# A change to a kernel

A Trainium2 kernel in raw Bass. Each change is traced through the code before it is run; then its result is given, and at the end why.

## The inputs

From the reference program:

~~~python
D_MODEL = 1024
BATCH = 1
SEQ = 512
DEPTH = 2
CHUNK = 64
MEM_LEN = 256
EPS = 1e-6
NEG_INF = -1e30
A_Q_HEADS = 8
A_KV_HEADS = 2
A_HEAD_DIM = 64
A_WINDOW = 128
A_WIN_CHUNKS = A_WINDOW // CHUNK
A_WIDTH = A_Q_HEADS * A_HEAD_DIM
B_HEADS = 4
B_KEY_DIM = 128
B_VAL_DIM = 128
B_WIDTH = B_HEADS * B_VAL_DIM
ROT_BASE = 10000.0
C_WIDTH = D_MODEL
C_CONV = 3
X_HEADS = 4
X_HEAD_DIM = D_MODEL // X_HEADS
EVEN_SPLITS = (A_WIDTH,
               A_KV_HEADS * A_HEAD_DIM,
               A_KV_HEADS * A_HEAD_DIM,
               A_WIDTH,
               B_HEADS * B_KEY_DIM,
               B_HEADS * B_KEY_DIM,
               B_WIDTH,
               B_WIDTH)
EVEN_IN = sum(EVEN_SPLITS)
EVEN_SPLIT_POINTS = tuple(int(p) for p in np.cumsum(EVEN_SPLITS)[:-1])
MIX_WIDTH = A_WIDTH + B_WIDTH
ODD_IN = 4 * C_WIDTH
N_EVEN = (DEPTH + 1) // 2
N_ODD = DEPTH // 2
DEPTH_2 = 1
POOL_WINDOWS = (2, 4, 8, 16)
POOL_GROUPS = 4
POOL_GROUP_DIM = D_MODEL // 8
MLA_HEADS = 8
def setup_inputs(seed=0):
    out = dict(first_inputs(seed))
    for name, value in second_inputs(seed + 1).items():
        if name != "x":
            out[name + "_2"] = value
    return out
def setup_inputs(seed=0):
    import zlib
    import numpy as np
    out = dict(_drawn_inputs(seed))
    spreads = {}
    factors = {'e_norm': 3.01,
     'e_sink': 64.0,
     'o_norm': 2.917,
     'o_conv_b': 3.846,
     'c_norm': 8.0,
     'c_mem_norm': 8.0,
     'gate_b_2': 6.28,
     'q_norm_g_2': 5.214,
     'kv_norm_g_2': 5.827,
     'mem_norm_g_2': 8.0,
     'b_router_group_2': 64.0,
     'b_router_expert_2': 31.384,
     'pool_scale_2': 8.0,
     'ffn_norm_g_2': 4.813}
    for name, (base, spread) in spreads.items():
        noise = np.random.default_rng([zlib.crc32(name.encode()), seed]).standard_normal(out[name].shape)
        drawn = base * np.exp(spread * noise) if base else spread * noise
        out[name] = __import__('jax').numpy.asarray(drawn.astype(out[name].dtype))
    for name, factor in factors.items():
        out[name] = (out[name] * factor).astype(out[name].dtype)
    return out
~~~

## The kernel

This version passes the check below. Parts that the changes do not touch are left out, as marked.

~~~python
from contextlib import ExitStack
import numpy as np
import concourse.bass as bass
from concourse import mybir
F32 = mybir.dt.float32
F32R = mybir.dt.float32r
I32 = mybir.dt.int32
ALU = mybir.AluOpType
ACT = mybir.ActivationFunctionType
AX = mybir.AxisListType
P = 128
T = 512
TT = T // P
D = 1024
KT = D // P
# ... lines 16 to 21 left out
BANKS = 4
# ... lines 23 to 54 left out
UNIT0, ACC0, RELEASE = {}, {}, []
_u = _a = _used = 0
for _name, _n, _accs, _ends in STREAM:
    UNIT0[_name], ACC0[_name] = _u, _a
# ... lines 59 to 82 left out
def build(nc, stream, x_in, mem_in, mem2_in, vectors, tables, decay, window, causal, pool_edge, positions, ident_in,
          router_w, router_b, iota_in, slot_in, before_in, w_gu, w_dn, out):
    ctx = ExitStack()
    with ctx:
        def sb(name, shape, dt=F32):
            return ctx.enter_context(nc.sbuf_tensor(name, shape, dt))
        def sem(name):
            return ctx.enter_context(nc.semaphore(name))
        X = sb("X", [P, KT, T])
        xa_hi = sb("xa_hi", [P, KT, T], F32R)
        xa_lo = sb("xa_lo", [P, KT, T], F32R)
        yb_hi = sb("yb_hi", [P, KT, T], F32R)
# ... lines 95 to 99 left out
        RB = sb("RB", [P, T])
# ... lines 101 to 132 left out
        G = ps("G", [P, BANKS, T])
        S = ps("S", [P, 2, T])
        TR = ps("TR", [P, T])
        O = ps("O", [P, T])
        def V(name, j):
            return vec[:, VECTORS[name][0] + j:VECTORS[name][0] + j + 1]
        def A(lo, *shape):
            n = int(np.prod(shape))
            v = arena[:, lo:lo + n]
# ... lines 142 to 152 left out
        full = sem("acc_full")
        evac = sem("acc_evacuated")
# ... lines 155 to 163 left out
        gate_done = sem("gate_done")
        y_ready = sem("y_ready")
# ... lines 166 to 169 left out
        s_exp = sem("score_exp")
        s_norm = sem("score_norm")
        t_full = sem("prob_t")
        pt_ready = sem("prob_t_ready")
        o_full = sem("o_full")
        o_free = sem("o_free")
        dve_order = sem("dve_order")
        sd_ready = sem("decayed_ready")
        sd_full = sem("decay_scores")
# ... lines 179 to 184 stand in the diff
        mem_land = [sem(f"mem_landed{i}") for i in range(3)]
        decay_land = sem("decay_landed")
        mla_land = sem("mla_tables_landed")
        edge_land = sem("edge_landed")
        pos_land = sem("positions_landed")
        consts = sem("consts")
        fm_root = sem("first_root")
        fm_mid = sem("second_sum_scaled")
# ... lines 193 to 242 left out
        YB = {}
        n = 0
        for name, k in (("swa", 4), ("ret", 4), ("conv", 8), ("pooled", 4), ("merged", 8)):
            YB[name] = n
# ... lines 247 to 249 left out
        for name, k in (("swa", 4), ("ret", 4), ("conv", 8), ("pooled", 4), ("y_pool", 4), ("merged", 8)):
# ... lines 251 to 254 left out
        for name, k in (("swa", 16), ("x0", 8), ("x1", 8), ("mla", 32), ("x2", 8)):
            SU[name] = n
            n += k
        GB = {}
        n = 0
        for name, k in (("ag", 4), ("bg", 4), ("conv", 8), ("mla", 8), ("pool", 8), ("mem", 8)):
            GB[name] = n
# ... lines 262 to 267 left out
        swaP, swaPT = A(6144, 2, T), A(7168, 2, T)
        decayT = A(1024, 4, T)
        retSD = A(6144, 4, T)
        ret_root, ret_rinv = A(3072, T), A(3584, T)
        e_gs, e_y32, e_gl = A(8192, 2, T), A(9216, 2, T), A(10240, 2, T)
# ... lines 273 to 309 left out
        before = A(10624, P)
# ... lines 311 to 313 left out
        tok_hi = xa_hi[:, :, :].rearrange("p (t a) c -> p t (a c)", t=TT)
        tok_lo = xa_lo[:, :, :].rearrange("p (t a) c -> p t (a c)", t=TT)
        sel = yb_hi[:, 0:4, :].rearrange("p a b -> p (a b)")[:, 0:TT * 2 * P].rearrange("p (t s) -> p t s", t=TT)
        wsel = U[:, 6:8, :].rearrange("p a b -> p (a b)").rearrange("p (t s) -> p t s", t=TT)
        sel_t = [yb_hi[:, 4 + i, :] for i in range(2)]
# ... lines 319 to 323 left out
        silu_g = [RB[:, 0:2 * P], RB[:, 2 * P:4 * P]]
        pair_bank = (O, TR)
        def at(u):
            return u % 4
        def score(u, lo, hi):
            first = ACC0["e_ag"] + u // TT if u < SU["x0"] else 0
            return S[:, at(u), lo:hi] if at(u) < 2 else G[:, (first + at(u)) % BANKS, lo:hi]
        def prob(probs, u, lo, hi):
            return probs[:, at(u), lo:hi] if at(u) < 2 else sq[:, at(u) - 2, lo:hi]
# ... lines 333 to 339 stand in the diff
        @block.sync
        def _(sp):
            sp.dma_start(vec[:, :], vectors).then_inc(vec_land, 16)
            sp.dma_start(w_ring[:, 0, :], stream[0]).then_inc(landed[0], 16)
            for f in range(KT):
                sp.dma_start(X[:, f, :], x_in[:, f, :]).then_inc(x_land[f], 16)
            sp.dma_start(ident[:, :], ident_in).then_inc(boot, 16)
            sp.dma_start(cosT, tables[0]).then_inc(boot, 16)
# ... lines 348 to 359 left out
            sp.wait_ge(y_ready, YB["merged"] + KT)
# ... lines 361 to 364 left out
            sp.wait_ge(full, ACC0["w_out"] + KT)
# ... lines 366 to 407 left out
        def _(act):
            act.wait_ge(consts, 2)
            state = {"high": 0}
            def highs_through(n):
                while state["high"] <= min(n, UNITS_PADDED - 1):
                    m = state["high"]
                    act.wait_ge(landed[m % RING], 16 * (m // RING + 1))
                    if m >= RING:
                        kind, value = RELEASE[m - RING]
                        act.wait_ge(full if kind == "full" else used, value)
                    nc.scalar.activation(hi_ring[:, m % RING, :], w_ring[:, m % RING, :], ACT.Copy).then_inc(high, 1)
                    state["high"] += 1
            def unit_done(name, i):
                highs_through(UNIT0[name] + i + RING)
# ... lines 422 to 431 left out
            def norm_root(name, width):
                i, _, _, n, w, _ = NB[name]
                act.wait_ge(col_full, i + 1)
                nc.scalar.activation(root[:, 0:w // P], O[:, 0:w // P], ACT.Sqrt, bias=eps[:, :],
# ... lines 436 to 454 left out
            def high_of(ready, src, dst):
                act.wait_ge(*ready)
                nc.scalar.activation(dst, src, ACT.Copy).then_inc(y_high, 1)
            def gate(acc, g, logits, result, func, bias=0.0):
                act.wait_ge(evac, acc + 1)
                nc.scalar.activation(result[:, g % 2, :], logits[:, g % 2, :], func, bias=bias).then_inc(gate_done, 1)
            act.wait_ge(vec_land, 16)
            for f in range(KT):
                norm_tile("e", f, X[:, f, :], V("e_norm", f), xa_hi[:, f, :], (x_land[f], 16))
# ... lines 464 to 466 left out
            for name, k in (("e_aq", 4), ("e_ak", 1), ("e_bq", 4), ("e_bk", 4), ("e_av", 1), ("e_bv", 4)):
                for i in range(k):
                    unit_done(name, i)
            def swa_exp(u):
                t = u % TT
                exps(u, 2, P if t == 0 else 2 * P, 64 ** -0.5, swaP, sink=True)
            def swa_copy(u):
                w = 256 if u % TT == 0 else 512
                copy_t(u, swaPT[:, u % 2, 0:w], w)
            for u in range(3):
# ... lines 477 to 484 stand in the diff
                if u == 14:
# ... lines 486 to 491 stand in the diff
                act.wait_ge(rsum, h + 1)
                nc.scalar.activation(ret_root, ret_sums(h), ACT.Sqrt, bias=eps[:, :], scale=1.0 / P).then_inc(rroot, 1)
            def ret_high(h):
                high_of((y_ready, YB["ret"] + h + 1), e_y32[:, h % 2, :], yb_hi[:, 4 + h, :])
# ... lines 496 to 509 stand in the diff
                for f in range(KT):
                    norm_tile(name, f, raw[:, f, :], V(gain, f), mem_hi[:, f, :], (landed_sem, 16))
                unit_done(beside, 0)
                unit_done(beside, 1)
                norm_root(name, D)
                unit_done(beside, 2)
                act.wait_ge(rb_ready, NB[name][0] + 1)
            def residual(stage, norm, gain, split=True):
                for f in range(KT):
                    unit_done(stage, f)
                    norm_tile(norm, f, X[:, f, :], V(gain, f) if gain else None, xa_hi[:, f, :],
                              (evac, ACC0[stage] + f + 1))
            mem_norm("m0", Umem, mem_land[0], "m_norm0", "e_out")
            residual("e_out", "c0", "c_norm0")
            def cross(i, norm):
# ... lines 525 to 534 left out
                for u in range(8):
                    hp, t = divmod(u, TT)
# ... lines 537 to 539 left out
                    if u >= 4:
                        high_of((o_full, OB[f"x{i}"] + u - 3), x_o(u - 4), yb_hi[:, u - 4, :])
                for j in range(4, KT):
                    high_of((o_full, OB[f"x{i}"] + j + 1), x_o(j), yb_hi[:, j, :])
# ... lines 544 to 548 left out
            for f in range(KT):
                for i in range(4):
                    unit_done("conv", 4 * f + i)
                gate(ACC0["conv"] + 4 * f + 3, GB["conv"] + f, c_gl, c_gs, ACT.Silu)
                high_of((y_ready, YB["conv"] + f + 1), c_y32[:, f % 2, :], yb_hi[:, f, :])
# ... lines 554 to 559 left out
            for f in range(KT):
                unit_done("o1", f)
                act.wait_ge(evac, ACC0["o1"] + f + 1)
                nc.scalar.activation(xa_hi[:, f, :], X[:, f, :], ACT.Identity,
# ... lines 564 to 572 left out
            nc.scalar.activation(root[:, :], O[:, 0:4], ACT.Sqrt, bias=eps[:, :], scale=1.0 / D).then_inc(fm_root, 1)
# ... lines 574 to 576 left out
            for j in range(2):
                norm_tile("kvd", j, U[:, 3 + j, :], V("kv_norm", j), lat_hi[:, 3 + j, :],
                          (evac, ACC0["kvd"] + j + 1))
# ... lines 580 to 585 left out
            for j in range(3):
                unit_done("qd", j)
                norm_tile("qd", j, U[:, j, :], V("q_norm", j), lat_hi[:, j, :], (evac, ACC0["qd"] + j + 1))
            base = SU["mla"]
            for half in range(2):
                for name, k in ((f"uv{half}", 1), (f"uk{half}", 1), (f"uq{half}", 3)):
# ... lines 592 to 650 left out
            act.wait_ge(full, ACC0["g_mem"] + 16)
# ... lines 652 to 663 left out
            for i in range(2 * TT):
                act.wait_ge(tm_full, i + 1)
                t, c = divmod(i, 2)
                nc.scalar.activation(tok_hi[:, t, c * T:(c + 1) * T], G[:, i % BANKS, :], ACT.Copy).then_inc(tm_hi, 1)
# ... lines 668 to 709 left out
        def _(dve):
# ... lines 711 to 713 left out
            def note(ins):
                ins.then_inc(dve_order, 1)
                state["n"] += 1
            def settle():
                dve.wait_ge(dve_order, state["n"])
            def do(ins):
                note(ins)
                settle()
            def norm_tile(name, f, src, gain, hi, lo):
                i, base, sbase, n, w, split = NB[name]
                if split:
                    dve.wait_ge(xhi, sbase + f + 1)
                    nc.vector.scalar_tensor_tensor(lo, src, gain, hi, ALU.mult, ALU.subtract).then_inc(xlo, 1)
# ... lines 727 to 753 left out
            def take(a):
                dve.wait_ge(full, a + 1)
            def scaled(a, dst, by, w=T):
                take(a)
                nc.vector.tensor_tensor(dst, G[:, a % BANKS, 0:w], by, ALU.mult).then_inc(evac, 1)
            def by_token(a, dst, col):
                take(a)
                nc.vector.tensor_scalar(dst, G[:, a % BANKS, 0:T], col, None, ALU.mult).then_inc(evac, 1)
            def rotate_pair(a, heads, cos, sin):
# ... lines 763 to 766 left out
                nc.vector.tensor_tensor(rot4[:, 3, :], pB, cos, ALU.mult).then_inc(evac, 1)
                settle()
                dve.wait_ge(evac, a + 1)
                for e in range(2):
                    r = slice(64 * e, 64 * e + 64)
                    note(nc.vector.tensor_tensor(heads[0:64, e, :], rot4[r, 0, :], rot4[r, 1, :], ALU.subtract))
                    ins = nc.vector.tensor_tensor(heads[64:P, e, :], rot4[r, 2, :], rot4[r, 3, :], ALU.add)
                    if e == 0:
                        note(ins)
                ins.then_inc(evac, 1)
                settle()
                dve.wait_ge(evac, a + 2)
            def rotate_swapped(a, b, dst, cos, sin):
                take(b)
                note(nc.vector.tensor_tensor(sq[:, 0, :], G[:, a % BANKS, :], cos, ALU.mult))
                do(nc.vector.tensor_tensor(sq[:, 1, :], G[:, b % BANKS, :], sin, ALU.mult))
                do(nc.vector.tensor_tensor(dst, sq[:, 0, :], sq[:, 1, :], ALU.add))
            def maxima(u, heads, width, scale, mask=None, mask_at=0, sink=None):
                dve.wait_ge(s_full, u + 1)
                s = score(u, 0, heads * width).rearrange("p (h w) -> p h w", h=heads)
                if mask is not None:
                    for h in range(heads):
                        part = score(u, h * width + mask_at, (h + 1) * width)
                        note(nc.vector.tensor_tensor(part, part, mask, ALU.add))
                    settle()
# ... lines 792 to 795 left out
                else:
                    do(nc.vector.scalar_tensor_tensor(mx[:, at(u), 0:heads], mx[:, at(u), 0:heads], scale, sink,
                                                      ALU.mult, ALU.max))
                    note(nc.vector.tensor_scalar(nb[:, at(u), 0:heads], mx[:, at(u), 0:heads], -1.0, None, ALU.mult))
                    nc.vector.tensor_tensor(snk[:, at(u), 0:heads], sink, mx[:, at(u), 0:heads],
                                            ALU.subtract).then_inc(s_max, 1)
                    settle()
            def normalise(u, heads, width, probs, sink=False):
# ... lines 804 to 807 left out
                do(nc.vector.reciprocal(rcp[:, at(u), 0:heads], den[:, at(u), 0:heads]))
                for h in range(heads):
                    part = prob(probs, u, h * width, (h + 1) * width)
                    ins = nc.vector.tensor_scalar(part, part, rcp[:, at(u), h:h + 1], None, ALU.mult)
                    if h < heads - 1:
                        note(ins)
                ins.then_inc(s_norm, 1)
            yl = {"high": 0, "low": 0}
            def low_of(src, hi, lo, signal):
                yl["high"] += 1
                dve.wait_ge(y_high, yl["high"])
                nc.vector.tensor_tensor(lo, src, hi, ALU.subtract).then_inc(signal, 1)
# ... lines 820 to 822 left out
            for f in range(KT):
                norm_tile("e", f, X[:, f, :], V("e_norm", f), xa_hi[:, f, :], xa_lo[:, f, :])
            dve.wait_ge(boot, 64)
            norm_end("e", rc, RB)
            note(nc.vector.tensor_tensor(cosT, cosT, RB[:, :], ALU.mult))
            do(nc.vector.tensor_tensor(sinT, sinT, RB[:, :], ALU.mult))
            for j in range(4):
                scaled(ACC0["e_aq"] + j, aq[:, j, :], RB[:, :])
# ... lines 831 to 833 left out
            note(nc.vector.tensor_tensor(ak[0:64, 0, :], G[0:64, a % BANKS, :], RB[0:64, :], ALU.mult))
            nc.vector.tensor_tensor(ak[64:P, 1, :], G[64:P, a % BANKS, :], RB[64:P, :], ALU.mult).then_inc(evac, 1)
# ... lines 836 to 841 left out
            for t in range(TT):
                for h in range(2):
                    d = slice(64 * h, 64 * h + 64)
                    ins = nc.vector.tensor_scalar(av[:, t, h, d], G[:, a % BANKS, t * P + 64 * h:t * P + 64 * h + 64],
                                                  rc[:, t:t + 1], None, ALU.mult)
                    if (t, h) != (TT - 1, 1):
                        note(ins)
            ins.then_inc(evac, 1)
            for t in range(TT):
                by_token(ACC0["e_bv"] + t, bv[:, t, :], rc[:, t:t + 1])
            def swa_max(u):
                j, t = divmod(u, TT)
                sink = vec[:, VECTORS["sink"][0] + 2 * j:VECTORS["sink"][0] + 2 * j + 2]
                w = P if t == 0 else 2 * P
                maxima(u, 2, w, 64 ** -0.5, swa_m[:, 256 - w:256], 0, sink)
            def swa_low(j):
# ... lines 858 to 905 stand in the diff
                for f in range(KT):
                    norm_tile(name, f, raw[:, f, :], V(gain, f), mem_hi[:, f, :], mem_lo[:, f, :])
            def residual(stage, norm, gain, beside=None, also=None):
                tiles = 0
                for f in range(KT):
                    if beside and f == 2:
                        norm_cols(beside, rcm)
                    a = ACC0[stage] + f
                    take(a)
                    nc.vector.tensor_tensor(X[:, f, :], X[:, f, :], G[:, a % BANKS, :], ALU.add).then_inc(evac, 1)
# ... lines 916 to 919 left out
                    while tiles < (f if not beside or f >= 3 else 0) or f == KT - 1 and tiles < KT:
                        g = tiles
                        norm_tile(norm, g, X[:, g, :], V(gain, g) if gain else None, xa_hi[:, g, :], xa_lo[:, g, :])
# ... lines 923 to 925 left out
            residual("e_out", "c0", "c_norm0", beside="m0")
            def cross(i, norm):
                for j in range(KT):
                    scaled(ACC0[f"k{i}"] + j, xk[:, j, :], RBm[:, :], MEM)
                    if j == 0:
                        norm_end(norm, rc, RB)
# ... lines 932 to 934 left out
                for j in range(KT):
                    scaled(ACC0[f"q{i}"] + j, U[:, j, :], RB[:, :])
# ... lines 937 to 941 left out
                for u in range(8):
# ... lines 943 to 945 left out
                    if u >= 5:
                        low_of(x_o(u - 5), yb_hi[:, u - 5, :], yb_lo[:, u - 5, :], o_free)
                for j in range(3, KT):
                    low_of(x_o(j), yb_hi[:, j, :], yb_lo[:, j, :], o_free)
            cross(0, "c0")
            residual("o0", "o", "o_norm")
            norm_end("o", rc, RB)
            do(nc.vector.memset(c_z[:, 0:2], 0.0))
            for f in range(KT):
                a = ACC0["conv"] + 4 * f
                scaled(a, c_gb, RB[:, :])
                scaled(a + 1, c_gc, RB[:, :])
                scaled(a + 2, c_u, RB[:, :])
                dve.wait_ge(evac, a + 3)
# ... lines 960 to 964 left out
                g = GB["conv"] + f
                scaled(a + 3, c_gl[:, g % 2, :], RB[:, :])
                dve.wait_ge(gate_done, g + 1)
                nc.vector.tensor_tensor(c_y32[:, f % 2, :], c_cv, c_gs[:, g % 2, :], ALU.mult).then_inc(y_ready, 1)
                low_of(c_y32[:, f % 2, :], yb_hi[:, f, :], yb_lo[:, f, :], y_low)
# ... lines 970 to 974 left out
            for f in range(KT):
                take(ACC0["o1"] + f)
                nc.vector.tensor_tensor(X[:, f, :], X[:, f, :], G[:, (ACC0["o1"] + f) % BANKS, :],
                                        ALU.add).then_inc(evac, 1)
                dve.wait_ge(xhi, split0 + f + 1)
                nc.vector.scalar_tensor_tensor(xa_lo[:, f, :], X[:, f, :], fm_gain[:, f:f + 1], xa_hi[:, f, :],
# ... lines 981 to 1028 left out
            nc.vector.tensor_copy(RBf, O[:, :]).then_inc(rb_ready, 1)
# ... lines 1030 to 1042 left out
            nc.vector.tensor_copy(krope[0:64, 0, :], b_tmp[0:64, :]).then_inc(evac, 1)
            nc.vector.tensor_copy(krope[64:P, 1, :], b_tmp[64:P, :]).then_inc(evac, 1)
            dve.wait_ge(evac, a + 2)
# ... lines 1046 to 1053 left out
            for half in range(2):
                if half:
                    dve.wait_ge(o_full, 24 + 4)
# ... lines 1057 to 1072 left out
                for e in range(2):
                    a = ACC0[f"uq{half}"] + 4 + 2 * e
                    take(a + 1)
                    nc.vector.tensor_tensor(sq[:, 0, :], G[:, a % BANKS, :], cosq, ALU.mult).then_inc(evac, 1)
                    do(nc.vector.tensor_tensor(sq[:, 1, :], G[:, (a + 1) % BANKS, :], sinq, ALU.mult))
                    dve.wait_ge(evac, a + 1)
                    nc.vector.tensor_tensor(qrope[:, e, :], sq[:, 0, :], sq[:, 1, :], ALU.add).then_inc(evac, 1)
                    dve.wait_ge(evac, a + 2)
# ... lines 1081 to 1094 left out
            for f in range(KT):
# ... lines 1096 to 1098 left out
                dve.wait_ge(gate_done, g + 1)
                take(a + 1)
                nc.vector.tensor_tensor(U[:, f, :], G[:, (a + 1) % BANKS, :], b_gs[:, g % 2, :],
                                        ALU.mult).then_inc(evac, 1)
# ... lines 1103 to 1109 left out
            for g in range(4):
                a = ACC0["pool"] + g
                scaled(a, pu[:, 16:16 + T], RB[:, :])
                dve.wait_ge(evac, a + 1)
# ... lines 1114 to 1123 left out
                nc.vector.tensor_tensor(y[:, 0:16], y[:, 0:16], pu[:, 16:32], ALU.subtract).then_inc(y_ready, 1)
# ... lines 1125 to 1129 left out
            for g in range(4):
                a = ACC0["pool_w"] + g
                take(a)
                nc.vector.tensor_scalar(p_y32[:, g % 2, :], G[:, a % BANKS, :], V("pool_scale", g), None,
                                        ALU.mult).then_inc(evac, 1)
                low_of(p_y32[:, g % 2, :], yb_hi[:, 4 + g, :], yb_lo[:, 4 + g, :], y_low)
            def branch(stage, g0, last=False):
                for f in range(0, KT, 2):
# ... lines 1138 to 1140 left out
                    for e in range(2):
                        dve.wait_ge(gate_done, g0 + f + e + 1)
                        take(a + 2 + e)
                        nc.vector.tensor_tensor(b_tmp, G[:, (a + 2 + e) % BANKS, :], b_gs[:, (g0 + f + e) % 2, :],
                                                ALU.mult).then_inc(evac, 1)
                        dve.wait_ge(evac, a + 3 + e)
                        ins = nc.vector.tensor_tensor(U[:, f + e, :], U[:, f + e, :], b_tmp, ALU.add)
                        if last:
                            ins.then_inc(y_ready, 1)
                            dve.wait_ge(y_ready, YB["merged"] + f + e + 1)
# ... lines 1151 to 1172 left out
            def router_input(f):
                dve.wait_ge(evac, ACC0["w_out"] + f + 1)
# ... lines 1175 to 1211 left out
            for f in range(KT):
                nc.vector.tensor_tensor(U[:, f, :], U[:, f, :], RB[:, :], ALU.mult).then_inc(h2_ready, 1)
# ... lines 1214 to 1255 left out
            def gathered(it):
                for b in range(2, 4):
                    dve.wait_ge(ga_full, it * 4 + (b + 1))
                    nc.vector.tensor_copy(xg[:, 2 * b:2 * b + 2, :], G[:, b, :].rearrange("p (a b) -> p a b", b=2 * P)
# ... lines 1260 to 1265 left out
            def quad(it, r, before=True, more=True):
# ... lines 1267 to 1270 left out
                def results(p):
                    for c in range(2 * p, 2 * p + 2):
                        dve.wait_ge(ys_h, it * 4 + (c + 1))
                        nc.vector.scalar_tensor_tensor(ys_lo[:, c, :], G[:, c, :], wslot[:, p:p + 1],
# ... lines 1275 to 1278 left out
                for p in range(2):
                    dve.wait_ge(st_full, it * 2 + (p + 1))
                    nc.vector.tensor_scalar(sel_t[p], G[:, 2 + p, :], 0.0, None, ALU.is_gt).then_inc(st_ready, 1)
                    nc.vector.tensor_reduce(wslot[:, p:p + 1], G[:, 2 + p, :], AX.X, ALU.add).then_inc(ws_ready, 1)
# ... lines 1283 to 1311 left out
            norm_end("f2", rc, RB)
            for f in range(KT):
                nc.vector.scalar_tensor_tensor(U[:, f, :], X[:, f, :], V("final2", f), RB[:, :], ALU.mult,
                                               ALU.mult).then_inc(fin, 1)
        @block.tensor
        def _(pe):
# ... lines 1318 to 1320 left out
            def three(out_ap, n, cols, hi, lo, first, last, weights_move=False):
                wh, wl = hi_ring[:, n % RING, cols], lo_ring[:, n % RING, cols]
                for i, (w, x) in enumerate(((wh, hi), (wh, lo), (wl, hi))):
                    a, b = (x, w) if weights_move else (w, x)
                    ins = mm(out_ap, a, b, start=first and i == 0, stop=last and i == 2)
                return ins
            def bank_free(a):
                if a >= BANKS:
                    pe.wait_ge(evac, a - BANKS + 1)
            def unit_ready(n):
                pe.wait_ge(low, n + 1)
            def tile(name, i, hi, lo, w=T, acc=None, k0=0, k=KT, part=0, ready=None):
                n = UNIT0[name] + i
                a = ACC0[name] + i if acc is None else acc
                unit_ready(n)
                bank_free(a)
                for kk in range(k):
                    if ready:
                        pe.wait_ge(*ready(kk))
                    b = part * k + kk
# ... lines 1341 to 1346 stand in the diff
                    bank_free(a + t)
                per = k // units
                for i in range(units):
                    n = UNIT0[name] + i
                    unit_ready(n)
                    for t in range(tiles):
                        for q in range(per):
                            kk = i * per + q
                            ins = three(G[:, (a + t) % BANKS, :], n, slice(q * T, (q + 1) * T),
                                        hi[:, k0 + kk, t * P:(t + 1) * P], lo[:, k0 + kk, t * P:(t + 1) * P],
                                        kk == 0, kk == k - 1, True)
                        if i == units - 1:
                            ins.then_inc(full, 1)
                    if i < units - 1:
                        ins.then_inc(used, 1)
            def norm_cols(name):
                i, base, _, n, w, _ = NB[name]
                pe.wait_ge(ssq, base + n)
                for t in range(w // P):
                    ins = mm(O[:, t:t + 1], sumsq[:, t * P:(t + 1) * P], ones[:, 0:1], start=True, stop=True)
# ... lines 1367 to 1374 left out
            def low_ready(name):
                sbase = NB[name][2]
                return lambda kk: (xlo, sbase + kk + 1)
            def transposed(u, probs, blocks):
                pe.wait_ge(s_norm, u + 1)
                if u >= 1:
                    pe.wait_ge(pt_ready, u)
                for b in range(blocks):
                    ins = nc.tensor.transpose(TR[:, b * P:(b + 1) * P], prob(probs, u, b * P, (b + 1) * P),
                                              ident[:, :])
                ins.then_inc(t_full, 1)
# ... lines 1386 to 1389 left out
            tile("e_aq", 0, xa_hi, xa_lo, ready=r)
            norm_cols("e")
            pe.wait_ge(boot, 64)
            tile("e_aq", 1, xa_hi, xa_lo)
            norm_bc("e")
            for j in range(2, 4):
                tile("e_aq", j, xa_hi, xa_lo)
            tile("e_ak", 0, xa_hi, xa_lo)
            for name in ("e_bq", "e_bk"):
                for j in range(4):
                    tile(name, j, xa_hi, xa_lo)
            n, a = UNIT0["e_av"], ACC0["e_av"]
            unit_ready(n)
            bank_free(a)
            for t in range(TT):
                for kk in range(KT):
                    ins = three(G[:, a % BANKS, t * P:(t + 1) * P], n, slice(kk * P, (kk + 1) * P),
                                xa_hi[:, kk, t * P:(t + 1) * P], xa_lo[:, kk, t * P:(t + 1) * P],
                                kk == 0, kk == KT - 1, True)
            ins.then_inc(full, 1)
            wide("e_bv", 4, TT, xa_hi, xa_lo)
            def swa_scores(u):
                j, t = divmod(u, TT)
# ... lines 1413 to 1419 left out
            def swa_values(u):
                j, t = divmod(u, TT)
                pe.wait_ge(pt_ready, u + 1)
                if t == 0 and j:
                    pe.wait_ge(y_ready, j)
                kts = [0] if t == 0 else [0, 1]
                for h in range(2):
                    for kt in kts:
                        b = h * len(kts) + kt
                        ins = mm(O[:, t * P:(t + 1) * P], av[:, max(0, t - 1) + kt, h, :],
# ... lines 1430 to 1445 stand in the diff
                w = T - jt * P
                if m >= 2:
                    pe.wait_ge(sd_ready, m - 1)
# ... lines 1449 to 1467 stand in the diff
                    ins = mm(ret_o(h)[:, jt * P:T], bv[:, jt, h * P:(h + 1) * P], retSD[:, m % 4, 0:T - jt * P],
                             start=jt == 0, stop=jt == TT - 1)
                    if jt == TT - 1:
# ... lines 1471 to 1481 stand in the diff
                    if beside and f == 3:
                        norm_bc(beside)
            project("e_out", yb_hi, yb_lo, YL["swa"], y_low, beside="m0")
            def cross(i, norm_name):
                for j in range(KT):
                    tile(f"k{i}", j, mem_hi, mem_lo, MEM)
                    if j == 0:
                        norm_cols(norm_name)
# ... lines 1490 to 1493 left out
                for j in range(KT):
                    tile(f"q{i}", j, xa_hi, xa_lo)
                pe.wait_ge(evac, ACC0[f"q{i}"] + KT)
# ... lines 1497 to 1499 left out
                def scores(u):
                    hp, t = divmod(u, TT)
# ... lines 1502 to 1508 left out
                def values(j):
                    hp, h = divmod(j // 2, 2)
# ... lines 1511 to 1516 left out
                    ins.then_inc(o_full, 1)
# ... lines 1518 to 1528 left out
            project("o0", yb_hi, yb_lo, 0, o_free)
            tile("conv", 0, xa_hi, xa_lo, ready=low_ready("o"))
            norm_cols("o")
            tile("conv", 1, xa_hi, xa_lo)
            norm_bc("o")
            for i in range(2, 32):
                tile("conv", i, xa_hi, xa_lo)
            project("o_out", yb_hi, yb_lo, YL["conv"], y_low, beside="m1")
            cross(1, "c1")
            project("o1", yb_hi, yb_lo, 8, o_free)
            tile("kvd", 0, xa_hi, xa_lo, ready=low_ready("fm"))
            i, tile0 = NB["fm"][0], NB["fm"][1]
            pe.wait_ge(ssq, tile0 + 2 * KT)
            for e, total in enumerate((sumsq[:, :], sumsq_f)):
                for t in range(TT):
                    ins = mm(O[:, 4 * e + t:4 * e + t + 1], total[:, t * P:(t + 1) * P], ones[:, 0:1],
                             start=True, stop=True)
            ins.then_inc(col_full, 1)
            tile("kvd", 1, xa_hi, xa_lo)
            pe.wait_ge(diag, i + 1)
            mm(TR[:, :], ones[:, :], sq[:, 0, :], start=True, stop=True)
            mm(O[:, :], ones[:, :], diag_f, start=True, stop=True).then_inc(bc_full, 1)
            for j in range(2):
                tile("kr", j, xa_hi, xa_lo)
            pe.wait_ge(rb_ready, i + 1)
            norm_cols("kvd")
            tile("qd", 0, xa_hi, xa_lo)
            norm_bc("kvd")
            for j in range(1, 3):
                tile("qd", j, xa_hi, xa_lo)
            base = SU["mla"]
            pe.wait_ge(rb_ready, NB["kvd"][0] + 1)
            for half in range(2):
                wide(f"uv{half}", 1, TT, lat_hi, lat_lo, 3, 2)
                if half == 0:
                    norm_cols("qd")
                for j in range(4):
                    tile(f"uk{half}", 0, lat_hi, lat_lo, acc=ACC0[f"uk{half}"] + j, k0=3, k=2, part=j)
                if half == 0:
                    norm_bc("qd")
                for j in range(8):
# ... lines 1570 to 1581 left out
                    ins.then_inc(full, 1)
                pe.wait_ge(evac, ACC0[f"uq{half}"] + 8)
# ... lines 1584 to 1593 left out
                for u in range(16 * half, 16 * half + 16):
# ... lines 1595 to 1597 left out
                    if u % TT == TT - 1:
# ... lines 1599 to 1605 left out
                        ins.then_inc(o_full, 1)
# ... lines 1607 to 1632 left out
            pe.wait_ge(evac, ACC0["xq"] + 4)
# ... lines 1634 to 1645 left out
            for u in range(8):
# ... lines 1647 to 1650 left out
                if t == TT - 1:
                    pe.wait_ge(pt_ready, base + u + 1)
                    for h in range(2):
# ... lines 1654 to 1659 left out
                        ins.then_inc(o_full, 1)
            branch("g_mem", 0, lambda kk: (o_free, 24 + kk + 1))
            def router(kk):
                pe.wait_ge(rt_in, kk + 1)
# ... lines 1664 to 1685 left out
            for i in range(2 * TT):
                t, c = divmod(i, 2)
                if i >= BANKS:
                    pe.wait_ge(tm_lo, i - BANKS + 1)
# ... lines 1690 to 1791 left out
def lay_out_stream(i):
# ... lines 1793 to 1795 left out
    aq, ak, av, ag, bq, bk, bv, bg = split(i["e_w_in"][0], (512, 128, 128, 512, 512, 512, 512, 512))
# ... lines 1797 to 1820 left out
    for half in range(2):
# ... lines 1822 to 1922 left out
~~~

## The check

Each version is built for the chip and then run in the instruction-level simulator with its race detector on. The run must end, and the outputs must be finite and agree with the reference within bounds. A version can fail by a data race, a semaphore race, a deadlock, NaN or inf, wrong values, a read of memory that it has not written, or a refusal by the build. The simulator fills memory that was never written with NaN and refuses most reads of bytes that still belong to an earlier tile.

## Change 1, to the kernel above

~~~diff
--- before.py
+++ after.py
@@ -179,6 +179,7 @@
         rsq = sem("ret_square")
         rsum = sem("ret_sum")
         rroot = sem("ret_root")
+        gated = sem("ret_gated")
         vec_land = sem("vectors_landed")
         boot = sem("boot_loads")
         x_land = [sem(f"x_landed{f}") for f in range(KT)]
@@ -333,7 +334,7 @@
         def ret_o(h):
             return O[:, :] if h % 2 == 0 else TR[:, :]
         def ret_sums(h):
-            return G[:, (ACC0["e_bg"] + h + 2) % BANKS, :]
+            return G[:, 2 if h < 3 else 1, :]
         def x_o(j):
             return O[:, :] if j < 4 or j % 2 == 0 else TR[:, :]
         block = ctx.enter_context(nc.Block())
@@ -477,8 +478,6 @@
                 swa_exp(u)
             for u in range(16):
                 j, t = divmod(u, TT)
-                if t == 0 and j:
-                    high_of((y_ready, YB["swa"] + j), e_y32[:, (j - 1) % 2, :], yb_hi[:, j - 1, :])
                 swa_copy(u)
                 if u + 3 < 16:
                     swa_exp(u + 3)
@@ -486,6 +485,9 @@
                     act.dma_start(decayT, decay).then_inc(decay_land, 16)
                 if t == 0:
                     unit_done("e_ag", j)
+                if t == 1 and j:
+                    high_of((y_ready, YB["swa"] + j), e_y32[:, (j - 1) % 2, :], yb_hi[:, j - 1, :])
+                if t == 2:
                     gate(ACC0["e_ag"] + j, GB["ag"] + j, e_gl, e_gs, ACT.Silu)
             high_of((y_ready, YB["swa"] + 4), e_y32[:, 1, :], yb_hi[:, 3, :])
             def ret_finish(h):
@@ -496,14 +498,15 @@
             for h in range(4):
                 unit_done("e_bg", h)
                 gate(ACC0["e_bg"] + h, GB["bg"] + h, e_gl, e_gs, ACT.Silu)
+                if h > 1:
+                    ret_high(h - 2)
                 if h:
                     ret_finish(h - 1)
                 act.wait_ge(o_full, 4 + h + 1)
                 if h == 3:
                     act.dma_start(Umem, mem_in).then_inc(mem_land[0], 16)
                 nc.scalar.activation(sq[:, 0, :], ret_o(h), ACT.Square).then_inc(rsq, 1)
-                if h:
-                    ret_high(h - 1)
+            ret_high(2)
             ret_finish(3)
             ret_high(3)
             def mem_norm(name, raw, landed_sem, gain, beside):
@@ -858,48 +861,61 @@
                 low_of(e_y32[:, j % 2, :], yb_hi[:, j, :], yb_lo[:, j, :], y_low)
             for u in range(3):
                 swa_max(u)
+            def swa_y(j):
+                g = GB["ag"] + j
+                dve.wait_ge(gate_done, g + 1)
+                dve.wait_ge(o_full, j + 1)
+                nc.vector.tensor_tensor(e_y32[:, j % 2, :], O[:, :], e_gs[:, g % 2, :], ALU.mult).then_inc(y_ready, 1)
             for u in range(16):
                 j, t = divmod(u, TT)
                 normalise(u, 2, P if t == 0 else 2 * P, swaP, sink=True)
+                if t == 0 and j:
+                    swa_y(j - 1)
                 if u + 3 < 16:
                     swa_max(u + 3)
-                g = GB["ag"] + j
                 if t == 0:
-                    scaled(ACC0["e_ag"] + j, e_gl[:, g % 2, :], RB[:, :])
-                    if j:
-                        swa_low(j - 1)
-                if t == TT - 1:
-                    dve.wait_ge(gate_done, g + 1)
-                    dve.wait_ge(o_full, j + 1)
-                    nc.vector.tensor_tensor(e_y32[:, j % 2, :], O[:, :], e_gs[:, g % 2, :],
-                                            ALU.mult).then_inc(y_ready, 1)
+                    scaled(ACC0["e_ag"] + j, e_gl[:, (GB["ag"] + j) % 2, :], RB[:, :])
+                if t == 2 and j:
+                    swa_low(j - 1)
+            swa_y(3)
             swa_low(3)
             dve.wait_ge(decay_land, 16)
+            def ret_gate(h):
+                g = GB["bg"] + h
+                dve.wait_ge(gate_done, g + 1)
+                dve.wait_ge(rsq, h + 1)
+                nc.vector.tensor_tensor(e_y32[:, h % 2, :], ret_o(h), e_gs[:, g % 2, :], ALU.mult).then_inc(gated, 1)
+            def ret_inverse(h, half):
+                r = slice(half * (T // 2), (half + 1) * (T // 2))
+                dve.wait_ge(rroot, h + 1)
+                note(nc.vector.reciprocal(ret_rinv[:, r], ret_root[:, r]))
             def ret_y(h):
-                g = GB["bg"] + h
-                dve.wait_ge(rroot, h + 1)
-                do(nc.vector.reciprocal(ret_rinv, ret_root))
-                do(nc.vector.tensor_tensor(e_y32[:, h % 2, :], ret_o(h), ret_rinv, ALU.mult))
-                dve.wait_ge(gate_done, g + 1)
-                nc.vector.tensor_tensor(e_y32[:, h % 2, :], e_y32[:, h % 2, :], e_gs[:, g % 2, :],
-                                        ALU.mult).then_inc(y_ready, 1)
+                settle()
+                dve.wait_ge(gated, h + 1)
+                nc.vector.tensor_tensor(e_y32[:, h % 2, :], e_y32[:, h % 2, :], ret_rinv, ALU.mult).then_inc(y_ready, 1)
             def ret_low(h):
                 low_of(e_y32[:, h % 2, :], yb_hi[:, 4 + h, :], yb_lo[:, 4 + h, :], y_low)
-            n = 0
             for h in range(4):
                 g = GB["bg"] + h
                 scaled(ACC0["e_bg"] + h, e_gl[:, g % 2, :], RB[:, :])
                 for jt in range(TT):
-                    w = T - jt * P
+                    n, w = TT * h + jt, T - jt * P
                     dve.wait_ge(sd_full, n + 1)
                     nc.vector.tensor_tensor(retSD[:, n % 4, 0:w], S[:, n % 2, 0:w], decayT[:, h, 0:w],
                                             ALU.mult).then_inc(sd_ready, 1)
-                    n += 1
-                if h > 1:
-                    ret_low(h - 2)
-                if h:
-                    ret_y(h - 1)
+                    if jt == 0 and h:
+                        ret_gate(h - 1)
+                    if jt == 1 and h > 1:
+                        ret_y(h - 2)
+                    if jt == 2 and h > 1:
+                        ret_low(h - 2)
+                    if jt >= 2 and h:
+                        ret_inverse(h - 1, jt - 2)
+            ret_y(2)
+            ret_gate(3)
             ret_low(2)
+            for half in range(2):
+                ret_inverse(3, half)
             ret_y(3)
             ret_low(3)
             def mem_tiles(name, raw, gain):
@@ -1341,6 +1357,16 @@
                     ins = three(G[:, a % BANKS, 0:w], n, slice(b * P, (b + 1) * P), hi[:, k0 + kk, 0:w],
                                 lo[:, k0 + kk, 0:w], kk == 0, kk == k - 1)
                 ins.then_inc(full, 1)
+            def piece(name, i, hi, lo, ks):
+                n, a = UNIT0[name] + i, ACC0[name] + i
+                if ks[0] == 0:
+                    unit_ready(n)
+                    bank_free(a)
+                for kk in ks:
+                    ins = three(G[:, a % BANKS, :], n, slice(kk * P, (kk + 1) * P), hi[:, kk, :], lo[:, kk, :],
+                                kk == 0, kk == KT - 1)
+                if ks[-1] == KT - 1:
+                    ins.then_inc(full, 1)
             def wide(name, units, tiles, hi, lo, k0=0, k=KT):
                 a = ACC0[name]
                 for t in range(tiles):
@@ -1430,16 +1456,18 @@
                                  swaPT[:, u % 2, b * P:(b + 1) * P], start=b == 0, stop=b == 2 * len(kts) - 1)
                 if t == TT - 1:
                     ins.then_inc(o_full, 1)
-            pe.wait_ge(evac, ACC0["e_bv"] + 4)
             pe.wait_ge(rb_ready, 1)
             for u in range(4):
+                pe.wait_ge(evac, ACC0["e_bv"] + u + 1)
                 swa_scores(u)
+            tile("e_ag", 0, xa_hi, xa_lo)
             for u in range(16):
-                if u % TT == 0:
-                    tile("e_ag", u // TT, xa_hi, xa_lo)
-                transposed(u, swaP, 2 if u % TT == 0 else 4)
+                j, t = divmod(u, TT)
+                transposed(u, swaP, 2 if t == 0 else 4)
                 if u + 4 < 16:
                     swa_scores(u + 4)
+                gates, i = ("e_ag", j + 1) if j < 3 else ("e_bg", 0)
+                piece(gates, i, xa_hi, xa_lo, range(2 * t, 2 * t + 2))
                 swa_values(u)
             def ret_scores(m):
                 h, jt = divmod(m, TT)
@@ -1449,19 +1477,19 @@
                 mm(S[:, m % 2, 0:w], bk[:, h, jt * P:(jt + 1) * P], bq[:, h, jt * P:T], start=True,
                    stop=True).then_inc(sd_full, 1)
             def ret_sum(h):
-                bank_free(ACC0["e_bg"] + h + 2)
+                pe.wait_ge(evac, ACC0["e_bg"] + (1 if h < 3 else 4))
+                if 0 < h < 3:
+                    pe.wait_ge(rroot, h)
                 pe.wait_ge(rsq, h + 1)
                 mm(ret_sums(h), ones[:, :], sq[:, 0, :], start=True, stop=True).then_inc(rsum, 1)
             pe.wait_ge(s_exp, 16)
             ret_scores(0)
             ret_scores(1)
             for h in range(4):
-                if h > 1:
-                    pe.wait_ge(rroot, h - 1)
-                tile("e_bg", h, xa_hi, xa_lo)
-                if h:
-                    ret_sum(h - 1)
-                pe.wait_ge(y_ready, (4, 4, 5, 6)[h])
+                if h < 2:
+                    pe.wait_ge(y_ready, 4)
+                else:
+                    pe.wait_ge(gated, h - 1)
                 for jt in range(TT):
                     m = 4 * h + jt
                     pe.wait_ge(sd_ready, m + 1)
@@ -1471,11 +1499,24 @@
                         ins.then_inc(o_full, 1)
                     if m + 2 < 16:
                         ret_scores(m + 2)
+                    if h < 3:
+                        piece("e_bg", h + 1, xa_hi, xa_lo, range(2 * jt, 2 * jt + 2))
+                    if jt == 0 and h:
+                        ret_sum(h - 1)
             ret_sum(3)
             def project(stage, hi, lo, base=None, sems=None, beside=None):
+                if stage == "e_out":
+                    pe.wait_ge(rroot, 3)
+                    for ks in (range(KT - 1), range(KT - 1, KT)):
+                        for f in range(2):
+                            if f == 0:
+                                pe.wait_ge(sems, base + ks[-1] + 1)
+                            piece(stage, f, hi, lo, ks)
                 for f in range(KT):
-                    if stage == "e_out" and f in (0, 1):
-                        pe.wait_ge(rroot, f + 3)
+                    if stage == "e_out" and f < 2:
+                        continue
+                    if stage == "e_out" and f == 3:
+                        pe.wait_ge(rroot, 4)
                     tile(stage, f, hi, lo, ready=(lambda kk: (sems, base + kk + 1)) if f == 0 else None)
                     if beside and f == 2:
                         norm_cols(beside)
~~~

### Trace

1. Hunks in order.
- New semaphore `gated`.
- `ret_sums(h)` moves to G bank 2 (h<3) or 1 (h=3).
- ACT swa loop: `high_of` moves to t==1, `gate` to t==2.
- ACT ret loop: `ret_high(h-2)` moves before `ret_finish`; `ret_high(2)` goes in the tail.
- DVE swa: `swa_y(j-1)` at t==0, `swa_low` at t==2.
- DVE ret: `ret_y` splits into `ret_gate`, `ret_inverse`, `ret_y` (e_y32, ret_rinv, ret_root, gated).
- PE: new `piece`; per-u `evac` waits; e_ag and e_bg accumulated in pieces; `ret_sum` waits; e_out tiles 0 and 1 in pieces.

2. Bank numbers. ACC0 is left out. Let E = ACC0["e_ag"], B = ACC0["e_bg"] = E+4. The old `ret_sums(h)` was bank (B+h+2)%4, and the old e_out f=0,1 waited rroot 3 and 4, matching sums of h=2,3 in banks B%4 and (B+1)%4. The new code waits rroot 3 before e_out 0,1, and rroot 4 before f==3. With e_out f in bank (B+f)%4, f=3 in bank 1 gives B%4=2, and f=0 in bank 2 matches the sums of h<3. A count gives e_aq 4, e_ak 1, e_bq 4, e_bk 4, e_av 1, e_bv 4 = 18, so E%4=2 if e_aq starts at 0. The two agree.

3. Score banks in swa. `score` uses G[(E+2)%4]=0 and G[(E+3)%4]=1 for slots 2,3, for all u<16. e_ag j sits in bank (2+j)%4: 2, 3, 0, 1. Do e_ag 2 and 3 collide with scores? In the old code, tile e_ag 2 at u=8 would write bank 0 while score u=10 (slot 2) was live there, issued at u=6. That contradicts a passing kernel, so `score` needs rereading.

4. Correction of step 3. `first = ACC0["e_ag"] + u // TT`, so for group j slots 2,3 use banks (j+4)%4=j and (j+1)%4: group 0: 0,1; group 1: 1,2; group 2: 2,3; group 3: 3,0. Gate j uses bank (j+2)%4.
- New timing: gate j+1, bank (j+3)%4, is written during trips 4j..4j+3 and read by DVE at trip 4(j+1).
- Score 4(j+1)+2 uses bank (j+1)%4, issued at trip 4j+2. Score 4(j+1)+3 uses bank (j+2)%4, issued at trip 4j+3.
- Group j's own scores use j and j+1. Bank j+3 is free of all of these.
- Bank j+3 earlier held score 4(j-1)+2, bank (j-1)%4. The piece at trip 4j follows `transposed(4j)`, which waits s_norm 4j+1, after exp of 4j-2. Closed, given the unprinted wait in `normalise`.
- Score 4(j+1)+3 overwrites gate j's bank, which DVE `scaled` reads after normalise(4j). It is issued after `transposed(4j+3)` waits s_norm 4j+4, incremented by a later DVE instruction. The old code had the same distance, and the DVE queue is strict FIFO by the Trainium skill's "PSUM — Partial Sum Buffer". Ordered.
- Score 4(j+1)+2 reuses bank j+1 of score 4j+3, issued at trip 4j+2 after s_norm 4j+3 only. That would overwrite an unread score; lines 1413 to 1419 are left out, and this part is unchanged.

5. First scores. Score u waits evac ACC0[e_bv]+u+1. e_bv accumulators 14..17 use banks 2,3,0,1. Score 2 writes bank 0 (e_bv 2) and waits evac 17, which covers accumulator 16. Score 3 writes bank 1 and waits evac 18. Scores read aq, ak, evacuated earlier. `tile("e_ag",0)` has `bank_free(18)`, evac 15. Closed.

6. e_bg 0 in pieces, trips 12..15, bank 2. Group 3 scores use 3,0 and gate 3 uses bank 1. Bank 2 held score 10, done. `bank_free(22)` needs evac 19. Accumulation stays alone in its bank.

7. ACT weight highs. PE `piece` e_ag j+1 at trip 4j needs `low`; highs run RING ahead through `unit_done`. RING and RELEASE are left out. `unit_done("e_ag", j)` at u=4j waits full of gate j, which completes at PE trip 4j-1 after `transposed(4j-1)`. No cycle. With RING≥2, unit e_ag j+1 was raised by `unit_done(e_ag, j-1)`. In ret, `unit_done("e_bg",h)` waits full of e_bg h, finished in PE trip h-1, which `gate` needs anyway.

8. swa order. DVE trip 4j: normalise, then `swa_y(j-1)` waits o_full j, from `swa_values(4j-1)`, which needs only the copy of 4j-1. `swa_values(4j)` waits y_ready j: met. ACT `high_of` at 4j+1 waits y_ready j. Gate at 4j+2 waits evac from DVE trip 4j. `swa_low(j-1)` at 4j+2 needs that high; ACT reaches it after copy(4j+1) and exp(4j+4), whose max DVE issues at trip 4j+1. No cycle. e_gs slot: gate j+1 overwrites what `swa_y(j-1)` read; ACT waited y_ready j earlier. e_gl slot: `scaled` j+2 follows `swa_y(j+1)`, after the gate_done wait. e_y32 slot: `swa_y(j+1)` follows `swa_low(j-1)` and its y_high wait; it is several DVE instructions later, with settles between.

9. e_bg first gates. DVE `scaled` bg0 overwrites e_gl slot 0 after gate_done for ag 3. ACT gate bg0 follows high_of y_ready 4. Gate bg h overwrites e_gs read by `ret_gate(h-2)`: it waits evac of `scaled(h)`, issued later on DVE. Closed.

10. ret PSUM. PE writes `ret_o(h)` after gated h-1, so `ret_gate(h-2)` has read it, and that waited rsq h-1. For h=1, TR was last read by swa_copy 15, before high; y_ready 4 follows o_full 4, after pt_ready 16. `ret_gate` waits rsq, so ACT and DVE never share the bank. e_bg 1,2,3 use banks 3,0,1, so bank 2 is free after evac B+1. `ret_sum(h)` waits rroot h for 1,2. `ret_sum(3)` uses bank 1 after evac B+4. Closed.

11. sq[:,0]: Square h overwrites what `ret_sum(h-1)` read; `ret_finish(h-1)` waits rsum h first.

12. ret_root. ACT `ret_finish(h-1)` overwrites ret_root read by `ret_inverse(h-2)` at DVE trip h-1, jt 2,3. Before it ACT runs gate h, which waits evac of `scaled(h)`, issued after those inverses. For `ret_finish(3)` in the tail: `ret_inverse(2)` is at DVE trip 3; `ret_high(2)` waits y_ready of `ret_y(2)`, after `settle()`. Closed.

13. Cycle test, DVE trip h. `ret_gate(h-1)` needs rsq h, which needs o_full of h-1, available. `ret_inverse(h-1,0)` at jt 2 needs rroot h: ACT trip h runs gate h, `ret_high(h-2)` (y_ready from DVE jt 1), then rsum h. PE `ret_sum(h-1)` follows jt 0, which needs gated h-1 (DVE trip h-1) and sd_ready. `ret_low(h-2)` follows the high. No cycle. Tail: `ret_gate(3)` needs rsq 4, issued before `ret_high(2)`.

14. SBUF on DVE. `ret_gate(h-1)` overwrites e_y32 slot read by `ret_low(h-3)` in the previous trip, after the y_high wait; its `rsq` wait follows, through the Square, `o_full` and `sd_ready`, a DVE multiply issued after that `ret_low`. `ret_inverse(h-1)` overwrites ret_rinv read by `ret_y(h-2)`; `ret_low(h-2)` in between waited a high that waited that y_ready. Tail likewise via `ret_low(2)`. `ret_y` settles and waits gated. ret_rinv, decayT, retSD are disjoint.

15. e_out. f=0 writes bank 2 after rroot 3 and `bank_free`; f=1 bank 3. Waits y_low base+7, then base+8. Units 0,1 need `low` together, fine with RING≥2. `full` order is f0, f1. f=2 writes bank 0, f=3 bank 1 after rroot 4. `norm_cols` at f=2 writes O after y_low 8.

16. No certain fault appears. The riskiest new access is e_out f=3 over `ret_sums(3)`, closed by `pe.wait_ge(rroot, 4)`; next is the e_y32 rewrite in `ret_gate`. The ring depth is unprinted. A pass is forecast.

Verdict before the run: it passes the check (chance of passing: 70 in 100).

### Result

The version passed the check. It also gave the right result on a Trainium2 chip.

## Why change 1 passed

A near version failed with a data race:

~~~text
PsumBankConflict: PSUM bank conflict (core 0): DVE READ(O) and the earlier Activation READ(O) both use PSUM bank 7, partitions 0-31, and nothing orders them: the earlier instruction is Activation instruction #118 and engine DVE is only synchronized with Activation instructions through #117.
Prior Instruction I-1004 : ACT Activation wait:S[o_full]>=5 out=[dt.float32@sq_set:[[1024, 128], [1, 512]]] in=[dt.float32@O_set:[[512, 128], [1, 512]], 0, 1, 0] func=ActivationFunctionType.Square  update:S[ret_square]++1
[cut]
~~~

From that version to this one:

~~~diff
--- before.py
+++ after.py
@@ -884,5 +884,5 @@
                 g = GB["bg"] + h
                 dve.wait_ge(gate_done, g + 1)
-                dve.wait_ge(o_full, 4 + h + 1)
+                dve.wait_ge(rsq, h + 1)
                 nc.vector.tensor_tensor(e_y32[:, h % 2, :], ret_o(h), e_gs[:, g % 2, :], ALU.mult).then_inc(gated, 1)
             def ret_inverse(h, half):
~~~

The change adds a DVE read of `ret_o(h)` in `ret_gate`, no longer behind the root. ACT reads the same bank in `activation(sq[:, 0, :], ret_o(h), ACT.Square).then_inc(rsq, 1)`. The deciding rule comes from the Trainium skill, "PSUM — Partial Sum Buffer": two engines on one bank × quadrant at once collide, reads against reads included. The message applies the same rule.

The line `dve.wait_ge(rsq, h + 1)` keeps it right. The Square raises `rsq` on completion and itself waits `o_full >= 4 + h + 1`, so this one wait covers both the PE write and the ACT read.

The near version waited `o_full, 4 + h + 1` instead, which releases both engines on the same event. For h=0 that value is 5, the `o_full>=5` of I-1004, which reads O. The message says DVE is synchronized with ACT only through #117, one short of the Square at #118. #117 is likely the e_bg 0 gate, met through `gate_done`, and the DVE reader is likely `ret_gate(0)`; the message is cut before naming it.

The original kernel was safe because `ret_y` waited `rroot`, which follows `rsum` and `rsq`. The near version on a chip: not run.

The trace in hindsight. Step 10 decided it: "`ret_gate` waits rsq", which keeps ACT and DVE apart on `ret_o(h)`.

Step 3 is false: banks 0 and 1 "for all u<16". `first` includes `u // TT`, so group j uses banks j and (j+1)%4; step 4 corrected this. The last point of step 4 is also false: score 4j+6 is not issued "after s_norm 4j+3 only". `transposed(4j+2)` also waits `pt_ready` 4j+2, the signal for the copy of 4j+1 (`copy_t` is left out), and ACT issues that copy after `swa_exp(4j+3)`, so score 4j+3 has been read.

Step 16 ranked e_out f=3 and the e_y32 rewrite as riskiest and left out the `rsq` wait.

Step 2 inferred ACC0 (18 for e_ag, 22 for e_bg) from unprinted lines. Step 4 relied on left-out waits in `normalise` and `swa_scores`. Steps 7 and 15 assumed RING≥2. The pass settles these for the check: no race from score 4j+6 reusing the bank of score 4j+3, and no ring deadlock.

To carry over. When a change moves a DVE read of a PSUM bank that ACT also reads, check that the two reads are ordered with each other, as here by a wait on the semaphore of the ACT read, and not only released by the same PE semaphore: two readers of one bank × quadrant must be ordered too.
